# A change to a kernel

A Trainium2 kernel in Tile for eight cores. Each change is traced through the code before it is run; then its result is given, and at the end why.

## The inputs

From the reference program:

~~~python
D_MODEL = 1024
BATCH = 1
SEQ = 2048
DEPTH = 1
GRID_W = 64
CTX_LEN = 256
ROPE_THETA = 10000.0
Q_BLOCK = 128
EPS = 1e-6
MLA_HEADS = 6
MLA_NOPE = 64
MLA_ROPE = 32
MLA_V = 64
MLA_Q_RANK = 256
MLA_KV_RANK = 128
GQA_HEADS = 6
GQA_KV_HEADS = 2
GQA_HEAD_DIM = 64
CONV_WIDTH = 256
D_FF = 4 * D_MODEL
MLA_OUT = MLA_HEADS * MLA_V
GQA_OUT = GQA_HEADS * GQA_HEAD_DIM
MIX_WIDTH = MLA_OUT + GQA_OUT + CONV_WIDTH
GQA_KV_W = GQA_KV_HEADS * GQA_HEAD_DIM
KV_COLS = MLA_KV_RANK + MLA_ROPE + 2 * GQA_KV_W
Q_COLS = MLA_Q_RANK + GQA_HEADS * GQA_HEAD_DIM
IN_COLS = KV_COLS + Q_COLS + 3 * CONV_WIDTH
ALPHA = (2.0 * DEPTH) ** 0.25
BETA = (8.0 * DEPTH) ** -0.25
N_MOD = 6
kernel_name = "hybrid_mla_gqa_shortconv_dit_trunk"
_drawn_inputs = setup_float32
def setup_float32(seed: int = 0) -> dict:
    key = jax.random.key(0)
    ks = jax.random.split(key, 24)
    nrm = jax.random.normal
    f32 = jnp.float32
    d = D_MODEL
    return {
        "x": nrm(ks[0], (BATCH, SEQ, d), f32),
        "c": nrm(ks[1], (BATCH, d), f32),
        "ctx": nrm(ks[2], (BATCH, CTX_LEN, d), f32),
        "c_ctx": nrm(ks[3], (d,), f32),
        "w_ada": nrm(ks[4], (DEPTH, d, N_MOD * d), f32) * (0.5 * d ** -0.5),
        "b_ada": nrm(ks[5], (DEPTH, N_MOD * d), f32) * 0.01,
        "w_in": nrm(ks[6], (DEPTH, d, IN_COLS), f32) * d ** -0.5,
        "g_cq": 1.0 + 0.1 * nrm(ks[7], (DEPTH, MLA_Q_RANK), f32),
        "w_uq": nrm(ks[8], (DEPTH, MLA_Q_RANK, MLA_HEADS * (MLA_NOPE + MLA_ROPE)), f32) * MLA_Q_RANK ** -0.5,
        "g_ckv": 1.0 + 0.1 * nrm(ks[9], (DEPTH, MLA_KV_RANK), f32),
        "w_ukv": nrm(ks[10], (DEPTH, MLA_KV_RANK, MLA_HEADS * (MLA_NOPE + MLA_V)), f32) * MLA_KV_RANK ** -0.5,
        "g_qn": 1.0 + 0.1 * nrm(ks[11], (DEPTH, GQA_HEAD_DIM), f32),
        "g_kn": 1.0 + 0.1 * nrm(ks[12], (DEPTH, GQA_HEAD_DIM), f32),
        "w_conv": nrm(ks[13], (DEPTH, 3, CONV_WIDTH), f32) * 3.0 ** -0.5,
        "w_o": nrm(ks[14], (DEPTH, MIX_WIDTH, d), f32) * (BETA * MIX_WIDTH ** -0.5),
        "ln1_g": 1.0 + 0.1 * nrm(ks[15], (DEPTH, d), f32),
        "ln1_b": 0.02 * nrm(ks[16], (DEPTH, d), f32),
        "w_mlp1": nrm(ks[17], (DEPTH, d, D_FF), f32) * d ** -0.5,
        "w_mlp2": nrm(ks[18], (DEPTH, D_FF, d), f32) * (BETA * D_FF ** -0.5),
        "ln2_g": 1.0 + 0.1 * nrm(ks[19], (DEPTH, d), f32),
        "ln2_b": 0.02 * nrm(ks[20], (DEPTH, d), f32),
    }
def setup_float32(seed=0):
    import zlib
    import numpy as np
    out = dict(_drawn_inputs(seed))
    spreads = {}
    factors = {'ctx': 8.0,
     'c_ctx': 8.0,
     'b_ada': 6.302,
     'g_cq': 8.0,
     'w_uq': 7.373,
     'g_ckv': 8.0,
     'g_qn': 8.0,
     'g_kn': 8.0,
     'ln1_b': 2.875,
     'ln2_b': 2.957}
    for name, (base, spread) in spreads.items():
        noise = np.random.default_rng([zlib.crc32(name.encode()), seed]).standard_normal(out[name].shape)
        drawn = base * np.exp(spread * noise) if base else spread * noise
        out[name] = __import__('jax').numpy.asarray(drawn.astype(out[name].dtype))
    for name, factor in factors.items():
        out[name] = (out[name] * factor).astype(out[name].dtype)
    return out
def setup_inputs():
    return {k: jnp.asarray(v).astype(jnp.bfloat16) for k, v in setup_float32(0).items()}
~~~

## The kernel

This version passes the check below. Parts that the changes do not touch are left out, as marked.

~~~python
import numpy as np
import concourse.bass as bass
import concourse.tile as tile
from concourse import mybir
from concourse.libnrt import PhysicalAddress, get_dma_mask_from_physical, logical_to_physical_core_id
BF = mybir.dt.bfloat16
FH = mybir.dt.float16
F32 = mybir.dt.float32
ACT = mybir.ActivationFunctionType
ALU = mybir.AluOpType
AX = mybir.AxisListType
ALPHA = 2.0 ** 0.25
EPS = 1e-6
ET = mybir.EngineType
S = 2048
RG = [list(range(8))]
def input_shard_spec():
    ax = ("core_a", "core_b", "hbm")
    return {
        "x": (None, ax, None),
        "ctx": (None, ax, None),
        "c": (None, ax),
        "c_ctx": (ax,),
        "w_ada": (None, ax, None),
    }
def _tables():
    pos = np.arange(S)
    row, col = pos // 64, pos % 64
    def cs(dim):
        nf = dim // 4
        inv = 10000.0 ** (-np.arange(nf, dtype=np.float64) / nf)
        ang = np.concatenate([row[:, None] * inv, col[:, None] * inv], axis=-1)
        cos = np.repeat(np.cos(ang), 2, axis=1).T
        sin = np.repeat(np.sin(ang), 2, axis=1).T.copy()
        sin[0::2] *= -1.0
        return cos, sin
    c64, s64 = cs(64)
    c32, s32 = cs(32)
    g = np.stack([np.tile(c64, (2, 1)), np.tile(s64, (2, 1))], axis=1)
    m = np.stack([np.tile(c32, (4, 1)), np.tile(s32, (4, 1))], axis=1)
    return g.astype(np.float16), m.astype(np.float16)
def kernel(tc: tile.TileContext, ins: dict, outs: list) -> None:
# ... lines 43 to 55 left out
    pid = nc.sync.partition_id()
    pidv = nc.gpsimd.partition_id()
    from contextlib import ExitStack
    with ExitStack() as es:
        cp = es.enter_context(tc.sbuf_pool(name="const", bufs=1))
        big = es.enter_context(tc.sbuf_pool(name="big", bufs=1))
        wk = es.enter_context(tc.sbuf_pool(name="wk", bufs=2))
        ps = es.enter_context(tc.psum_pool(name="ps", bufs=1))
        def S1(shape, dt=F32, name="s1"):
            return ps.tile(shape, dt, tag="s1", bufs=2, name=name)
        def S2(shape, dt=F32, name="s2"):
            return ps.tile(shape, dt, tag="s2", bufs=3, name=name)
        def PV(shape, dt=F32, name="pv"):
            return ps.tile(shape, dt, tag="pv", bufs=1, name=name)
        M1 = cp.tile([128, 8, 32], F32, name="M1")
        M2 = cp.tile([128, 8, 32], F32, name="M2")
        KG = big.tile([128, 2, 2304], FH, tag="KG", name="KG")
        KT2 = [big.tile([128, 3, 2304], FH, tag=f"B{i + 1}", name=f"KT{i}") for i in range(2)]
        VG = big.tile([128, 8, 2, 130], FH, tag="VG", name="VG")
        VM = big.tile([128, 8, 2, 390], FH, tag="C", name="VM")
        VCGr = big.tile([32, 8, 130], FH, tag="VCGr", name="VCGr")
        VCMr = big.tile([32, 8, 390], FH, tag="VCMr", name="VCMr")
        HB = cp.tile([128, 10, 4], FH, name="HB")
        man = ExitStack()
        man.enter_context(tc.manual_schedule(engines={ET.PE, ET.Activation, ET.DVE, ET.Pool, ET.SP}))
        ccr = cp.tile([128, 2], BF, name="ccr")
        wada = big.tile([128, 6144], BF, tag="wada", name="wada")
        cstt = cp.tile([128, 3, 128], FH, name="cstt")
        ident = cstt[:, 0, :]
        swp = cstt[:, 1, :]
        xin = big.tile([128, 2, 1024], BF, tag="xin", name="xin")
        zin = big.tile([32, 1024], BF, tag="KTs", name="zin")
        winA = big.tile([128, 8, 1056], BF, tag="A1", name="winA")
        winB = big.tile([128, 8, 768], BF, tag="A2", name="winB")
        winv = ins["w_in"][0].rearrange("(j p) c -> p j c", p=128)
        prA = cp.tile([48, 128], BF, name="prA")
        prC = cp.tile([5, 128], BF, name="prC")
        prB = cp.tile([22, 128], BF, name="prB")
        rg = cp.tile([128, 2, 256], FH, name="rg")
        rm = cp.tile([128, 2, 256], FH, name="rm")
        wukv = cp.tile([128, 768], BF, name="wukv")
        wuq = cp.tile([128, 2, 576], BF, name="wuq")
        nc.scalar.dma_start(ccr[:, 1:2], ins["c_ctx"][:].unsqueeze(1))
        nc.scalar.preload_act_table_set("natural_log_exp_and_others")
        nc.scalar.dma_start(cstt[:], cst_d[:, :, :])
        nc.scalar.dma_start(zin[:], ins["ctx"][0])
        nc.sync.dma_start(ccr[:, 0:1], ins["c"][0, :].unsqueeze(1))
        nc.sync.dma_start(wada[:, 0:2048], ins["w_ada"][0][:, 0:2048])
        nc.sync.dma_start(xin[:], ins["x"][0].rearrange("(t p) d -> p t d", p=128))
        nc.sync.dma_start(prA[:], ins["b_ada"][0].rearrange("(r c) -> r c", c=128))
        nc.sync.dma_start(prC[0:1, :], ins["g_ckv"][:, :])
        nc.sync.dma_start(prC[1:2, 0:64], ins["g_kn"][:, :])
        nc.sync.dma_start(prC[1:2, 64:128], ins["g_kn"][:, :])
        nc.sync.dma_start(prC[2:3, 0:64], ins["g_qn"][:, :])
        w1v = ins["w_mlp1"][0].rearrange("(j p) c -> p j c", p=128)
        w2v = ins["w_mlp2"][0].rearrange("(j p) c -> p j c", p=128)
        warm = cp.tile([128, 512], BF, name="warm")
        nc.vector.memset(warm[:], 1.0)
        epsc = cp.tile([128, 2], F32, name="epsc")
        nc.vector.memset(epsc[:, 0:1], EPS)
        nc.vector.memset(epsc[:, 1:2], EPS / ALPHA ** 2)
        onesf = cp.tile([128, 128], BF, name="onesf")
        nc.vector.memset(onesf[:], 1.0)
        bonesf = cp.tile([128, 128], BF, name="bonesf")
# ... lines 120 to 124 left out
        CC = ccs.enter_context(tc.collective(
            replica_groups=RG,
            shared_outs=[M1[:], M2[:], KG[0:64], KT2[0][0:96], KT2[1][0:96], VG[:], VM[:], VCGr[:], VCMr[:], HB[:]], sems=8))
        def send(k, dst, src, pat):
            return CC.remote_dma_broadcast_einops(dst, src, remote_sem=CC.sems[k], repeat=pat)
        def heat(n):
            w = PV([128, 512], name="wm")
            for _ in range(n):
                nc.tensor.matmul(w[:], lhsT=warm[:, 0:128], rhs=warm[:], start=True, stop=True)
        sc = cp.tile([128, 2], F32, name="sc")
        nc.scalar.activation(sc[:], ccr[:], ACT.Exp, scale=-1.0)
        nc.vector.tensor_scalar(sc[:], sc[:], 1.0, None, op0=ALU.add)
        nc.vector.reciprocal(sc[:], sc[:])
        sh = cp.tile([128, 2], FH, name="sh")
        nc.vector.tensor_tensor(sh[:], sc[:], ccr[:], op=ALU.mult)
        heat(5)
        adp = PV([128, 16, 2], name="adp")
        for t in range(16):
            nc.tensor.matmul(adp[:, t, :], lhsT=wada[:, t * 128:(t + 1) * 128], rhs=sh[:], start=True, stop=True)
        heat(3)
        ads = cp.tile([128, 32], F32, name="ads")
        nc.vector.tensor_copy(ads[:], adp[:].rearrange("p t c -> p (t c)"))
        n = send(0, M1[:], ads[:], "R p f -> S p R f")
        CC.wait_inc(CC.sems[0], n, acquire=[M1[:]])
        nc.vector.memset(winA[0:1, 0, 128:130], 0.0)
        nc.sync.dma_start(winA[:, :, 128:416], winv[:, :, 128:416])
        nc.sync.dma_start(prC[2:3, 64:128], ins["g_qn"][:, :])
        nc.sync.dma_start(prC[3:5, :], ins["g_cq"][0].rearrange("(r c) -> r c", c=128))
        nc.sync.dma_start(rg[:], gtab_d[:, :, bass.ds(pid * 256, 256)])
        nc.sync.dma_start(winA[:, :, 672:1056], winv[:, :, 672:1056])
        nc.sync.dma_start(winA[:, :, 0:128], winv[:, :, 0:128])
# ... lines 156 to 159 left out
        identb = cp.tile([128, 128], BF, name="identb")
        nc.vector.tensor_copy(identb[:], ident)
        PAD16 = 33632256.0
        KTs = big.tile([96, 6, 288], FH, tag="KTs2", name="KTs")
        KGs = big.tile([64, 2, 288], FH, tag="KGs", name="KGs")
        VGs = big.tile([128, 2, 2, 65], FH, tag="VGs", name="VGs")
        VMs = big.tile([128, 2, 6, 65], FH, tag="VMs", name="VMs")
        VCGs = big.tile([32, 2, 65], FH, tag="VCGs", name="VCGs")
        VCMs = big.tile([32, 6, 65], FH, tag="VCMs", name="VCMs")
        QT = big.tile([128, 6, 256], FH, tag="QT", name="QT")
        QG = big.tile([128, 6, 256], FH, tag="QG", name="QG")
        AM = [cp.tile([128, 2, 128], FH, name=f"AM{i}") for i in range(2)]
# ... lines 172 to 179 left out
        def pad(e, K, r0):
            e.memset(K[r0:128].rearrange("p h c -> p (h c)").bitcast(F32), PAD16)
# ... lines 182 to 197 left out
        pT = cp.tile([128, 48], F32, name="pT")
        nc.vector.tensor_copy(pT[:], pps[:, 0:48])
        bT = pT[:, 0:48]
        nc.vector.tensor_scalar(pT[:, 8:16], pT[:, 8:16], 1.0, None, op0=ALU.add)
        heat(7)
        ppc = PV([128, 64], BF, name="ppc")
        nc.tensor.transpose(ppc[:, 0:5], prC[:], identb[0:5, 0:5])
        pC = cp.tile([128, 5], F32, name="pC")
        gqs = cp.tile([128, 3], F32, name="gqs")
        Mx = cp.tile([128, 16, 2], F32, name="Mx")
        nc.vector.tensor_reduce(Mx[:].rearrange("p t c -> p (t c)"), M1[:].rearrange("p r f -> p f r"), AX.X, ALU.add)
        nc.vector.tensor_tensor(Mx[:], Mx[:], bT[:, 0:16].unsqueeze(2).to_broadcast([128, 16, 2]), op=ALU.add)
        uT = big.tile([128, 8, 288], FH, tag="uT", name="uT")
        ct = wk.tile([128, 8, 32], F32, tag="t1", name="ct")
        JO = [0, 4, 1, 5, 2, 6, 3, 7]
        for j in JO:
            tp = tps[j // 4]
            jj = j % 4
            if j < 4:
                nc.vector.tensor_scalar(uT[:, j, 0:256], tp[:, jj, :], Mx[:, 8 + j, 0:1], Mx[:, j, 0:1], op0=ALU.mult, op1=ALU.add)
            else:
                nc.scalar.activation(uT[:, j, 0:256], tp[:, jj, :], ACT.Identity, scale=Mx[:, 8 + j, 0:1], bias=Mx[:, j, 0:1])
            if j == 0:
                nc.vector.tensor_tensor(ct[:], tpc[:], Mx[:, 8:16, 1:2].to_broadcast([128, 8, 32]), op=ALU.mult)
                nc.vector.tensor_tensor(uT[:, :, 256:288], ct[:], Mx[:, 0:8, 1:2].to_broadcast([128, 8, 32]), op=ALU.add)
        def proj(ps_ap, c0, n, rows=288):
            for k, j in enumerate(JO):
                l = winA[:, j, c0:c0 + n] if c0 < 1056 else winB[:, j, c0 - 1056:c0 - 1056 + n]
                nc.tensor.matmul(ps_ap, lhsT=l, rhs=uT[:, j, 0:rows], start=(k == 0), stop=(k == 7))
        def square(pp, rows):
            sq = wk.tile([128, rows], BF, tag="sq", bufs=3, name="sq")
            nc.scalar.activation(sq[:], pp, ACT.Square)
            return sq
        def stat(sqs, onesm, rows, mk):
            st = mk([128, rows], name="st")
            for i, sq in enumerate(sqs):
                nc.tensor.matmul(st[:], lhsT=onesm, rhs=sq[:], start=(i == 0), stop=(i == len(sqs) - 1))
            return st
        def rstd(st, n, rows):
            r = wk.tile([128, rows], F32, tag="rstd", bufs=3, name="rstd")
            nc.scalar.activation(r[:], st[:], ACT.Ln, scale=1.0 / n, bias=epsc[:, 0:1])
            nc.scalar.activation(r[:], r[:], ACT.Exp, scale=-0.5)
            return r
# ... lines 241 to 247 left out
        def vgt(t):
            nn = 128 if t < 2 else 32
            for j in range(8):
                nc.tensor.matmul(vg[0:nn, t, :], lhsT=uT[:, j, t * 128:t * 128 + nn], rhs=winA[:, j, 288:416], start=(j == 0), stop=(j == 7))
        def sendK(k, K, Ks):
            n1 = send(k, K[:, :, 0:2048].rearrange("p h (r c) -> p h r c", r=8), Ks[:, :, 0:256], "R p h f -> S p h R f")
            n2 = send(k, K[:, :, 2048:2304].rearrange("p h (r c) -> p h r c", r=8), Ks[:, :, 256:288], "R p h f -> S p h R f")
            CC.wait_inc(CC.sems[k], n1 + n2, acquire=[K])
        def sendV(k, V, Vs, VCr, VCs):
            n1 = send(k, V[:].rearrange("p r t c -> p r (t c)"), Vs[:].rearrange("p t h c -> p (t h c)"), "R p f -> S p R f")
            n2 = send(k, VCr[:], VCs[:].rearrange("p h c -> p (h c)"), "R p f -> S p R f")
            CC.wait_inc(CC.sems[k], n1 + n2, acquire=[V[:], VCr[:]])
        VCG = big.tile([128, 2, 130], FH, tag="VCG", name="VCG")
        VCM = big.tile([128, 2, 390], FH, tag="VCM", name="VCM")
# ... lines 262 to 265 left out
        def gq_proj(jj):
            if jj == 2:
                gqp[2] = S2([128, 256], name="gq2")[:]
            proj(gqp[jj], 672 + jj * 128, 128, rows=256)
            sqq.append(square(gqp[jj], 256))
        gqn = [None] * 3
        rq_ = [None] * 3
        def gq_fin(jj, st):
            rq_[jj] = rstd(st, 64, 256)
        def gq_nrm(jj):
            gqn[jj] = wk.tile([128, 256], FH, tag="gqn", bufs=2, name="gqn")
            nc.vector.scalar_tensor_tensor(gqn[jj][:], gqp[jj], gqs[:, 0:1], rq_[jj][:], op0=ALU.mult, op1=ALU.mult)
        def gq_rope(jj):
            rq = S2([128, 256], name="rq")
            nc.tensor.matmul(rq[:], lhsT=swp, rhs=gqn[jj][:], start=True, stop=True)
            t1 = wk.tile([128, 256], F32, tag="t1", name="t1")
            t2 = wk.tile([128, 256], F32, tag="t2", name="t2")
            nc.gpsimd.tensor_tensor(t1[:], gqn[jj][:], rg[:, 0, :], op=ALU.mult)
            nc.vector.tensor_tensor(t2[:], rq[:], rg[:, 1, :], op=ALU.mult)
            for i in range(2):
                q = slice(i * 64, i * 64 + 64)
                nc.vector.tensor_tensor(QG[0:64, jj * 2 + i, :], t1[q], t2[q], op=ALU.add)
# ... lines 288 to 290 left out
        gkn = wk.tile([128, 288], FH, tag="gkn", bufs=1, name="gkn")
        nc.vector.scalar_tensor_tensor(gkn[:], gk[:], pC[:, 1:2], r_g[:], op0=ALU.mult, op1=ALU.mult)
        vgt(0)
        st0 = stat([sqq[0]], bonesf[:], 256, S2)
        rot = PV([128, 256], name="rot")
        nc.tensor.matmul(rot[:], lhsT=swp, rhs=gkn[:, 0:256], start=True, stop=True)
        t1 = wk.tile([128, 256], F32, tag="t1", name="t1")
        t2 = wk.tile([128, 256], F32, tag="t2", name="t2")
# ... lines 299 to 312 left out
        vgt(2)
        st1 = stat([sqq[1]], bonesf[:], 256, PV)
        nc.scalar.copy(VCGs[:, :, 0:64], vg[0:32, 2, :].rearrange("p (h c) -> p h c", h=2))
        gq_fin(1, st1)
        nc.scalar.copy(VGs[:, :, :, 0:64], vg[:, 0:2, :].rearrange("p t (h c) -> p t h c", h=2))
        gq_rope(0)
# ... lines 319 to 321 left out
        nc.sync.dma_start(wada[:, 2048:6144], ins["w_ada"][0][:, 2048:6144])
        nc.sync.dma_start(prB[0:6, :], ins["w_conv"][0].rearrange("w (r c) -> (w r) c", c=128))
        nc.sync.dma_start(prB[6:14, :], ins["ln1_g"][0].rearrange("(r c) -> r c", c=128))
        nc.sync.dma_start(prB[14:22, :], ins["ln1_b"][0].rearrange("(r c) -> r c", c=128))
        gq_nrm(1)
        gq_proj(2)
        gq_rope(1)
        st2 = stat([sqq[2]], bonesf[:], 256, PV)
        gq_fin(2, st2)
        ck = S2([128, 288], name="ck")
        proj(ck[:], 0, 128)
        sqc = square(ck[:], 288)
        ckn = big.tile([128, 288], FH, tag="ckn", name="ckn")
        nc.scalar.copy(ckn[:], ck[:])
        pk = wk.tile([128, 288], FH, tag="pk", bufs=1, name="pk")
        kps = wk.tile([96, 288], FH, tag="kps", bufs=1, name="kps")
        kpr = wk.tile([96, 288], FH, tag="kpr", bufs=1, name="kpr")
        wuv = wukv[:].rearrange("p (h c) -> p h c", c=128)[:, :, 64:128]
        cqn = big.tile([128, 2, 256], FH, tag="cqn", name="cqn")
        X = {}
        def m_stat():
            stc = stat([sqc], onesf[:], 288, PV)
            X["rc"] = rstd(stc, 128, 288)
        def m_kp():
            kp = S2([128, 288], name="kp")
            for jj in range(2):
                for a in range(4):
                    nc.tensor.matmul(kp[32 * a:32 * a + 32, :], lhsT=winA[:, 2 * a + jj, 128:160], rhs=uT[:, 2 * a + jj, 0:288], start=(jj == 0), stop=(jj == 1))
            nc.scalar.copy(pk[:], kp[:])
        def m_ckn():
            nc.vector.scalar_tensor_tensor(ckn[:], ckn[:], pC[:, 0:1], X["rc"][:], op0=ALU.mult, op1=ALU.mult)
        def m_kpr():
            rot2 = PV([128, 256], name="rot2")
            kp2 = S2([128, 288], name="kp2")
            nc.tensor.matmul(kp2[64:96, :], lhsT=cstt[:, 2, 0:32], rhs=pk[:], start=True, stop=True)
            nc.tensor.matmul(rot2[64:96, :], lhsT=cstt[:, 2, 32:64], rhs=pk[:, 0:256], start=True, stop=True)
            nc.scalar.copy(kps[64:96], kp2[64:96, :])
            u1 = wk.tile([96, 256], F32, tag="t1", name="u1")
            u2 = wk.tile([96, 256], F32, tag="t2", name="u2")
            nc.gpsimd.tensor_tensor(u1[64:96], kps[64:96, 0:256], rm[64:96, 0, :], op=ALU.mult)
            nc.vector.tensor_tensor(u2[64:96], rot2[64:96, :], rm[64:96, 1, :], op=ALU.mult)
            nc.vector.tensor_tensor(kpr[64:96, 0:256], u1[64:96], u2[64:96], op=ALU.add)
            nc.scalar.copy(kpr[64:96, 256:288], kps[64:96, 256:288])
        def m_kn(h):
            kn = S2([128, 288], name="kn")
            for a in range(2):
                c = (h + a) * 128
                nc.tensor.matmul(kn[64 * a:64 * a + 64, :], lhsT=wukv[:, c:c + 64], rhs=ckn[:], start=True, stop=True)
            for a in range(2):
                nc.scalar.copy(KTs[0:64, h + a, :], kn[64 * a:64 * a + 64, :])
        def m_pe(i):
            nc.scalar.copy(KTs[64:96, 3 * i:3 * i + 3, :], kpr[64:96, :].unsqueeze(1).to_broadcast([32, 3, 288]))
            sendK(3 + 2 * i, KT2[i][0:96], KTs[:, 3 * i:3 * i + 3, :])
        def m_vp(t):
            nn = 128 if t < 2 else 32
            vp = S2([128, 6, 64], name="vp")
            nc.tensor.matmul(vp[0:nn], lhsT=ckn[:, t * 128:t * 128 + nn], rhs=wuv, start=True, stop=True)
            nc.scalar.copy(VMs[:, t, :, 0:64] if t < 2 else VCMs[:, :, 0:64], vp[0:nn])
        def m_v():
            sendV(4, VM, VMs, VCMr, VCMs)
            for i in range(4):
                nc.sync.dma_start(VCM[32 * i:32 * i + 32, :, :], VCMr[:].rearrange("p (t i) c -> p t i c", i=4)[:, :, i, :])
        def q_cq(i):
            cqp[i] = S2([128, 256], name="cq")[:]
            proj(cqp[i], 416 + i * 128, 128, rows=256)
            X["sq%d" % i] = square(cqp[i], 256)
            nc.scalar.copy(cqn[:, i, :], cqp[i])
        def q_stat():
            stq = stat([X["sq0"], X["sq1"]], onesf[:], 256, PV)
            X["rq"] = rstd(stq, 256, 256)
        def q_cqn():
            for i in range(2):
                nc.vector.scalar_tensor_tensor(cqn[:, i, :], cqn[:, i, :], gqs[:, 1 + i:2 + i], X["rq"][:], op0=ALU.mult, op1=ALU.mult)
        mixT = big.tile([128, 8, 256], FH, tag="mixT", name="mixT")
        prx = big.tile([128, 2, 258], FH, name="prx")
        pr = prx[:, :, 1:257]
        cbs = big.tile([128, 2, 256], FH, name="cbs")
        chs = [None, None]
        def conv_a(j):
            a = S2([128, 256], name="cva")
            proj(a[:], 1056 + j * 128, 128, rows=256)
            chs[j] = wk.tile([128, 256], FH, tag="sq", bufs=3, name="chs")
            nc.scalar.copy(chs[j][:], a[:])
        def conv_b(j):
            a = S2([128, 256], name="cvc")
            proj(a[:], 1568 + j * 128, 128, rows=256)
            nc.scalar.copy(pr[:, j, :], a[:])
            nc.gpsimd.tensor_tensor(pr[:, j, :], pr[:, j, :], chs[j][:], op=ALU.mult)
        def conv_c(j):
            b = S2([128, 256], name="cvb")
            proj(b[:], 1312 + j * 128, 128, rows=256)
            nc.scalar.copy(cbs[:, j, :], b[:])
        def halo():
            hal = cp.tile([128, 2, 2], FH, name="hal")
            nc.gpsimd.tensor_copy(hal[:, 0, :], pr[:, :, 0])
            nc.gpsimd.tensor_copy(hal[:, 1, :], pr[:, :, 255])
            n = send(7, HB[:, 1:9, :], hal[:].rearrange("p a b -> p (a b)"), "R p f -> S p R f")
            CC.wait_inc(CC.sems[7], n, acquire=[HB[:]])
        ad2 = {}
        def ada2(q):
            if q == 0:
                ad2["p"] = S2([128, 32], name="adp2")
                ad2["s"] = cp.tile([128, 32], F32, name="ads2")
            for t in range(q * 16, q * 16 + 16):
                nc.tensor.matmul(ad2["p"][:, t:t + 1], lhsT=wada[:, 2048 + t * 128:2048 + (t + 1) * 128], rhs=sh[:, 0:1], start=True, stop=True)
            if q == 1:
                nc.scalar.copy(ad2["s"][:], ad2["p"][:])
                n = send(6, M2[:], ad2["s"][:], "R p f -> S p R f")
                CC.wait_inc(CC.sems[6], n, acquire=[M2[:]])
        def mq(h):
            qp = S2([128, 256], name="qp")
            for i in range(2):
                for a in range(2):
                    c = (h + a) * 96
                    nc.tensor.matmul(qp[64 * a:64 * a + 64, :], lhsT=wuq[:, i, c:c + 64], rhs=cqn[:, i, :], start=(i == 0), stop=(i == 1))
            for a in range(2):
                nc.scalar.copy(QT[0:64, h + a, :], qp[64 * a:64 * a + 64, :])
        qr = {}
        def mq_pe(h, nh):
            qp = S2([128, 256], name="qpe")
            for i in range(2):
                for a in range(nh):
                    c = (h + a) * 96 + 64
                    nc.tensor.matmul(qp[32 * a:32 * a + 32, :], lhsT=wuq[:, i, c:c + 32], rhs=cqn[:, i, :], start=(i == 0), stop=(i == 1))
            qr[h] = wk.tile([128, 256], FH, tag="gqn", bufs=2, name="qr")
            nc.scalar.copy(qr[h][0:32 * nh], qp[0:32 * nh, :])
        def mq_rope(h, nh):
            n = 32 * nh
            rq = S2([128, 256], name="rqm")
            nc.tensor.matmul(rq[0:n, :], lhsT=swp[0:n, 0:n], rhs=qr[h][0:n, :], start=True, stop=True)
            t1 = wk.tile([128, 256], F32, tag="t1", name="t1")
            t2 = wk.tile([128, 256], F32, tag="t2", name="t2")
            nc.gpsimd.tensor_tensor(t1[0:n], qr[h][0:n, :], rm[0:n, 0, :], op=ALU.mult)
            nc.vector.tensor_tensor(t2[0:n], rq[0:n, :], rm[0:n, 1, :], op=ALU.mult)
            for a in range(nh):
                r = slice(32 * a, 32 * a + 32)
                nc.gpsimd.tensor_tensor(QT[64:96, h + a, :], t1[r], t2[r], op=ALU.add)
        W = {}
        def load(nm, tag, shape, src):
            W[nm] = big.tile(shape, BF, tag=tag, name=nm)
            nc.sync.dma_start(W[nm][:], src)
        pB = cp.tile([128, 22], F32, name="pB")
        def params2():
            pps2 = S2([128, 64], BF, name="pps2")
            nc.tensor.transpose(pps2[:, 0:22], prB[:], identb[0:22, 0:22])
            nc.scalar.copy(pB[:], pps2[:, 0:22])
        Mv = cp.tile([128, 32], F32, name="Mv")
        uA = cp.tile([128, 8], F32, name="uA")
        uB = cp.tile([128, 8], F32, name="uB")
        Mvh = cp.tile([128, 32], FH, name="Mvh")
        def mods():
            nc.gpsimd.tensor_tensor(M2[:, 0:4], M2[:, 0:4], M2[:, 4:8], op=ALU.add)
            nc.gpsimd.tensor_tensor(M2[:, 0:2], M2[:, 0:2], M2[:, 2:4], op=ALU.add)
            nc.gpsimd.tensor_tensor(Mv[:], M2[:, 0], M2[:, 1], op=ALU.add)
            nc.gpsimd.tensor_tensor(Mv[:], Mv[:], pT[:, 16:48], op=ALU.add)
            nc.gpsimd.tensor_copy(Mvh[:, 8:32], Mv[:, 8:32])
            nc.gpsimd.tensor_scalar(Mvh[:, 0:8], Mv[:, 0:8], 1.0 / ALPHA, None, op0=ALU.mult)
            t14 = cp.tile([128, 8], F32, name="t14")
            nc.gpsimd.tensor_scalar(t14[:], Mv[:, 16:24], 1.0, None, op0=ALU.add)
            nc.gpsimd.tensor_tensor(uA[:], t14[:], pB[:, 6:14], op=ALU.mult)
            nc.gpsimd.tensor_tensor(uB[:], t14[:], pB[:, 14:22], op=ALU.mult)
            nc.gpsimd.tensor_tensor(uB[:], uB[:], Mv[:, 8:16], op=ALU.add)
        rows = {}
        mrow = nc.dram_tensor("mrow", [2, 1024], FH)
        def bcrow(i, ci, nm):
            rows[nm] = big.tile([128, 1024], FH, tag=nm, name=nm)
            nc.sync.dma_start(mrow[i, :].rearrange("(j p) -> p j", p=128), Mvh[:, ci * 8:ci * 8 + 8])
            nc.sync.dma_start(rows[nm][:], mrow[i, :].partition_broadcast(128))
        def conv_pool():
            nc.gpsimd.tensor_copy(prx[:, :, 0], HB[:, bass.ds(pidv, 1), 2:4].rearrange("p o c -> p (o c)"))
            nc.gpsimd.tensor_copy(prx[:, :, 257], HB[:, bass.ds(pidv + 2, 1), 0:2].rearrange("p o c -> p (o c)"))
            for j in range(2):
                acc = wk.tile([128, 256], F32, tag="t1", name="acc")
                tmp = wk.tile([128, 256], F32, tag="t2", name="tmp")
                nc.gpsimd.tensor_scalar(acc[:], prx[:, j, 0:256], pB[:, j:j + 1], None, op0=ALU.mult)
                for w in range(1, 3):
                    nc.gpsimd.tensor_scalar(tmp[:], prx[:, j, w:w + 256], pB[:, 2 * w + j:2 * w + j + 1], None, op0=ALU.mult)
                    nc.gpsimd.tensor_tensor(acc[:], acc[:], tmp[:], op=ALU.add)
                nc.gpsimd.tensor_tensor(mixT[:, 6 + j, :], acc[:], cbs[:, j, :], op=ALU.mult)
        def fold(eng, w, a, row):
            eng.tensor_tensor(w[:, a, :].bitcast(FH), w[:, a, :], rows[row][:], op=ALU.mult)
        def load_early():
            load("wo", "A2", [128, 8, 1024], ins["w_o"][0].rearrange("(j p) c -> p j c", p=128))
        def load_ln():
            W["lnr"] = big.tile([128, 4, 1024], BF, tag="VCMr", name="lnr")
            for i, nm in enumerate(["ln1_g", "ln1_b", "ln2_g", "ln2_b"]):
                nc.sync.dma_start(W["lnr"][:, i, :], ins[nm][0].partition_broadcast(128))
            for i in range(2):
                nc.gpsimd.tensor_scalar(W["lnr"][:, i, :].bitcast(FH), W["lnr"][:, i, :], ALPHA, None, op0=ALU.mult)
        T = {}
        def at(step, f, *args):
            T.setdefault(step, []).append((f, args))
# ... lines 514 to 542 left out
        O = big.tile([128, 2, 768], FH, tag="uT", name="O")
        order = list(range(6, 12)) + list(range(6))
        def hd(h):
            if h >= 6:
                g = h - 6
                return QG, g, KG, g // 3, 64, VG, VCG, g // 3
            return QT, h, KT2[h // 3], h % 3, 96, VM, VCM, h
        mxs = {}
        dq = []
        def p1_chunk(n):
# ... lines 553 to 557 left out
            if c6 == 0:
                mxs[idx] = wk.tile([128, 2, 3], F32, tag="mx", bufs=3, name="mx")
# ... lines 560 to 565 left out
            if idx == 11 and c == 2:
                A = AM[t]
                nm = wk.tile([128, 2], F32, tag="nm", bufs=3, name="nm")
# ... lines 569 to 571 left out
            elif c6 == 5:
                A = AM[0 if kd == 64 else 1]
                nm = wk.tile([128, 2], F32, tag="nm", bufs=3, name="nm")
# ... lines 575 to 579 left out
        def p1_fin(idx):
            if idx >= 12:
                return
            Q, qi, K, ki, kd, _, _, _ = hd(order[idx])
            A = AM[0 if kd == 64 else 1]
            mt = S2([128, 2, 128], name="mt")
            for t in range(2):
                nc.tensor.matmul(mt[:, t, :], lhsT=A[:, t, :], rhs=ident, start=True, stop=True)
            nc.scalar.copy(Q[kd:kd + 2, qi, :], mt[kd:kd + 2].rearrange("p t c -> p (t c)"))
        def p1_fin11(t):
            mt = S2([128, 128], name="mt")
            nc.tensor.matmul(mt[:], lhsT=AM[t][:, t, :], rhs=ident, start=True, stop=True)
            nc.scalar.copy(QT[96:98, order[11], t * 128:(t + 1) * 128], mt[96:98, :])
        LEAD = 9
        NS = 12
        Ps = {}
        pvs = {}
        def pv_group(idx, g):
# ... lines 598 to 602 left out
            P = Ps[idx]
# ... lines 604 to 608 left out
            if g == 8:
                pe = wk.tile([128, 2, 65], F32, tag="pe", name="pe")
                nc.scalar.copy(pe[:], pv[:])
                rc = wk.tile([128, 2], F32, tag="rc", name="rc")
                dq.append(lambda: nc.vector.reciprocal(rc[:], pe[:, :, 64]))
                def onorm():
                    for t in range(2):
                        nc.vector.tensor_scalar(O[:, t, h * 64:h * 64 + 64], pe[:, t, 0:64], rc[:, t:t + 1], None, op0=ALU.mult)
                dq.append(onorm)
        def tail_pair(j):
            tp = S2([128, 256], FH, name="tpo")
            for t in range(2):
                nc.tensor.transpose(tp[:, t * 128:(t + 1) * 128], O[:, t, j * 128:(j + 1) * 128], ident)
            nc.scalar.copy(mixT[:, j, :], tp[:])
        jorder = [6, 7, 3, 4, 5, 0, 1, 2]
        X["u2T"] = big.tile([128, 8, 256], FH, tag="KTs2", name="u2T")
        ys = []
        mvs = [wk.tile([128, 4], F32, tag="bmv", name="bmv") for t in range(2)]
        zns = [big.tile([128, 1024], FH, tag="zn%d" % t, name="zn") for t in range(2)]
        def y_new(t):
            ys.append(S1([128, 1024], name="y"))
        def y_part(t, c, k):
            cs_ = slice(c * 512, (c + 1) * 512)
            if k == 0:
                nc.tensor.matmul(ys[t][:, cs_], lhsT=identb[:], rhs=xin[:, t, cs_], start=True, stop=False)
            else:
                j = jorder[k - 1]
                nc.tensor.matmul(ys[t][:, cs_], lhsT=mixT[:, j, t * 128:(t + 1) * 128], rhs=W["wo"][:, j, cs_].bitcast(FH), start=False, stop=(k == 8))
        def stats(y, mv, st, ec):
            nc.vector.bn_aggr(mv[:, 0:2], st[:])
            nc.scalar.activation(mv[:, 2:3], mv[:, 1:2], ACT.Ln, bias=epsc[:, ec:ec + 1])
            nc.scalar.activation(mv[:, 3:4], mv[:, 2:3], ACT.Exp, scale=-0.5)
        def norm_v(t):
            for c in range(2):
                cs_ = slice(c * 512, (c + 1) * 512)
                nc.vector.tensor_scalar(zns[t][:, cs_], ys[t][:, cs_], mvs[t][:, 0:1], mvs[t][:, 3:4], op0=ALU.subtract, op1=ALU.mult)
        def norm(t, y, mv, dst):
            nc.vector.scalar_tensor_tensor(mv[:, 2:3], mv[:, 0:1], -1.0, mv[:, 3:4], op0=ALU.mult, op1=ALU.mult)
            nc.vector.tensor_scalar(dst[0], y[:, 0:512], mv[:, 0:1], mv[:, 3:4], op0=ALU.subtract, op1=ALU.mult)
            nc.scalar.activation(dst[1], y[:, 512:1024], ACT.Identity, scale=mv[:, 3:4], bias=mv[:, 2:3])
        def ustage(t, halves=(0, 1)):
            q = slice(t * 128, (t + 1) * 128)
            for half in halves:
                tp = S2([128, 4, 128], FH, name="tpu")
                for jj in range(4):
                    j = half * 4 + jj
                    nc.tensor.transpose(tp[:, jj, :], zns[t][:, j * 128:(j + 1) * 128], ident)
                for jj in range(4):
                    j = half * 4 + jj
                    if half:
                        nc.scalar.activation(X["u2T"][:, j, q], tp[:, jj, :], ACT.Identity, scale=uA[:, j:j + 1], bias=uB[:, j:j + 1])
                    else:
                        nc.vector.tensor_scalar(X["u2T"][:, j, q], tp[:, jj, :], uA[:, j:j + 1], uB[:, j:j + 1], op0=ALU.mult, op1=ALU.add)
        def axrow(t):
            nc.gpsimd.tensor_tensor(X["ax1"][:, t, :], zns[t][:], W["lnr"][:, 0, :].bitcast(FH), op=ALU.mult)
            nc.gpsimd.tensor_tensor(X["ax1"][:, t, :], X["ax1"][:, t, :], W["lnr"][:, 1, :].bitcast(FH), op=ALU.add)
        def mlp1(f, q0, qn):
            wt = W["w1q%d" % (f // 8)]
            fo = (f % 8) * 128
            hp = S2([128, 256], name="hp")
            for j in range(8):
                nc.tensor.matmul(hp[:, 0:qn], lhsT=wt[:, j, fo:fo + 128], rhs=X["u2T"][:, j, q0:q0 + qn], start=(j == 0), stop=(j == 7))
            rl = wk.tile([128, 256], BF, tag="rl", bufs=3, name="rl")
            nc.scalar.activation(rl[:, 0:qn], hp[:, 0:qn], ACT.Relu)
            if qn == 128 and q0 == 0 and f >= 2:
                nc.scalar.activation(X["rT"][f // 16][:, f % 16, 0:128], rl[:, 0:128], ACT.Square)
                return
            nc.vector.tensor_tensor(X["rT"][f // 16][:, f % 16, q0:q0 + qn], rl[:, 0:qn], rl[:, 0:qn], op=ALU.mult)
        def bns(t):
            st = wk.tile([128, 2, 6], F32, tag="bst", name="bst")
            for c in range(2):
                nc.vector.bn_stats(st[:, c, :], ys[t][:, c * 512:(c + 1) * 512])
            return st
        TS = [(t, i, list(range(4 * g, min(4 * g + 4, 18)))) for t in range(2) for i in (10, 11) for g in range(5)]
        def tail_step(n):
            if n >= len(TS):
                return
            t, i, kts = TS[n]
            Q, qi, K, ki, kd, _, _, _ = hd(order[i])
            if t == 0 and kts[0] == 0:
                Ps[i] = big.tile([128, 18, 256], FH, tag="P", bufs=2, name="P")
            s = S2([128, 4, 128], name="sT")
            for e, kt in enumerate(kts):
                nc.tensor.matmul(s[:, e, :], lhsT=K[:, ki, kt * 128:(kt + 1) * 128], rhs=Q[:, qi, t * 128:(t + 1) * 128], start=True, stop=True)
            nc.scalar.activation(Ps[i][:, kts[0]:kts[-1] + 1, t * 128:(t + 1) * 128], s[:, 0:len(kts), :], ACT.Exp)
        def tail_pv(n):
# ... lines 695 to 705 left out
            if kts[-1] == 17:
                rc = wk.tile([128, 2], F32, tag="rc", name="rc")
                nc.vector.reciprocal(rc[:, 0:1], pv[:, 64:65])
                nc.vector.tensor_scalar(O[:, t, h * 64:h * 64 + 64], pv[:, 0:64], rc[:, 0:1], None, op0=ALU.mult)
        def tail_tile(j, t, cpy=nc.vector.tensor_copy):
            tp = S2([128, 128], FH, name="tpo")
            nc.tensor.transpose(tp[:], O[:, t, j * 128:(j + 1) * 128], ident)
            cpy(mixT[:, j, t * 128:(t + 1) * 128], tp[:])
        if True:
            PRO = {
# ... lines 716 to 731 left out
            for step in range(10 * 9 + 2):
# ... lines 733 to 735 left out
                if idx < 10:
                    h = order[idx]
                    Q, qi, K, ki, kd, _, _, _ = hd(h)
                    if g == 0:
                        Ps[idx] = big.tile([128, 18, 256], FH, tag="P", bufs=2, name="P")
# ... lines 741 to 761 left out
            yq = [(t, c, k) for t in range(2) for k in range(8) for c in range(2)]
            for n in range(2, 22):
# ... lines 764 to 775 left out
                if n >= 3:
                    for _ in range(2):
                        if yq and (yq[0][0] == 0 or n >= 14):
                            y_part(*yq.pop(0))
                if n == 9:
                    tail_pair(order[8] // 2)
                if n == 13:
                    tail_tile(2, 0)
                if n == 14:
                    y_part(0, 0, 8)
                    y_part(0, 1, 8)
                    st0 = bns(0)
                    nc.vector.bn_aggr(mvs[0][:, 0:2], st0[:])
                if n == 17:
                    nc.scalar.activation(mvs[0][:, 2:3], mvs[0][:, 1:2], ACT.Ln, bias=epsc[:, 1:2])
                    nc.scalar.activation(mvs[0][:, 3:4], mvs[0][:, 2:3], ACT.Exp, scale=-0.5)
                    norm_v(0)
            while yq:
                y_part(*yq.pop(0))
        load("w1q2", "C", [128, 8, 1024], w1v[:, :, 2048:3072])
        load("w1q3", "B2", [128, 8, 1024], w1v[:, :, 3072:4096])
        X["ax1"] = big.tile([128, 2, 1024], FH, tag="QT", name="ax1")
        X["rT"] = [big.tile([128, 16, 256], BF, tag="P", bufs=2, name="rT") for _ in range(2)]
# ... lines 799 to 802 left out
        y_part(1, 0, 8)
        y_part(1, 1, 8)
        st1 = wk.tile([128, 2, 6], F32, tag="bst", name="bst")
        nc.vector.bn_stats(st1[:, 0, :], ys[1][:, 0:512])
        mlp1(0, 0, 128)
        nc.vector.bn_stats(st1[:, 1, :], ys[1][:, 512:1024])
        nc.vector.bn_aggr(mvs[1][:, 0:2], st1[:])
        mlp1(1, 0, 128)
        mlp1(2, 0, 128)
        nc.scalar.activation(mvs[1][:, 2:3], mvs[1][:, 1:2], ACT.Ln, bias=epsc[:, 1:2])
        nc.scalar.activation(mvs[1][:, 3:4], mvs[1][:, 2:3], ACT.Exp, scale=-0.5)
        mlp1(3, 0, 128)
        norm_v(1)
# ... lines 816 to 837 left out
        OUTs = big.tile([128, 2, 1024], BF, tag="mixT", name="OUTs")
        OUTr = [big.tile([128, 8, 1024], BF, tag=g, name="OUTr") for g in ("C", "B2")]
        zf = big.tile([128, 1024], F32, tag="xin", name="zf")
        for t in range(2):
            y = S1([128, 1024], name="y2")
            st = wk.tile([128, 4, 6], F32, tag="bst", name="bst")
            mv = wk.tile([128, 4], F32, tag="bmv", name="bmv")
# ... lines 845 to 860 left out
            def zg(lo, hi):
                nc.vector.scalar_tensor_tensor(zf[:, lo:hi], zf[:, lo:hi], mv[:, 0:1], W["lnr"][:, 2, lo:hi], op0=ALU.subtract, op1=ALU.mult)
            def zo(lo, hi):
                nc.vector.scalar_tensor_tensor(OUTs[:, t, lo:hi], zf[:, lo:hi], mv[:, 3:4], W["lnr"][:, 3, lo:hi], op0=ALU.mult, op1=ALU.add)
# ... lines 865 to 888 left out
        PC = [slice(256 * k, 256 * k + 256) for k in range(4)]
        with tc.collective(replica_groups=RG, shared_outs=[OUTr[1][:]], sems=4) as cl:
            for arm in tc.SwitchCoreId([ET.Pool, ET.SP, ET.Activation], n=128):
# ... lines 892 to 898 left out
                else:
# ... lines 900 to 904 left out
                    for c, cs_ in enumerate(PC):
                        cl.wait_inc(cl.sems[c], tot, acquire=[OUTr[1][:, 1:8, cs_]])
                        e = nc.sync if c % 2 else nc.scalar
                        e.dma_start(ov[1][:, 0, cs_], OUTs[:, 1, cs_])
# ... lines 909 to 911 left out
~~~

## The check

Each version is built for the chip and then run in the instruction-level simulator with its race detector on. The run must end, and the outputs must be finite and agree with the reference within bounds. A version can fail by a data race, a semaphore race, a deadlock, NaN or inf, wrong values, a read of memory that it has not written, or a refusal by the build. The simulator fills memory that was never written with NaN and refuses most reads of bytes that still belong to an earlier tile. Tile gives a tile its slot at its first write; tiles of one tag take their slots in the order in which the code first writes them, while other ready work may be reordered; a deadlock over slots is found when the kernel is built.

## Change 1, to the kernel above

~~~diff
--- before.py
+++ after.py
@@ -19,9 +19,6 @@
     return {
         "x": (None, ax, None),
         "ctx": (None, ax, None),
-        "c": (None, ax),
-        "c_ctx": (ax,),
-        "w_ada": (None, ax, None),
     }
 def _tables():
     pos = np.arange(S)
@@ -67,8 +64,8 @@
             return ps.tile(shape, dt, tag="s2", bufs=3, name=name)
         def PV(shape, dt=F32, name="pv"):
             return ps.tile(shape, dt, tag="pv", bufs=1, name=name)
-        M1 = cp.tile([128, 8, 32], F32, name="M1")
-        M2 = cp.tile([128, 8, 32], F32, name="M2")
+        M1 = cp.tile([128, 8, 4], F32, name="M1")
+        M2 = cp.tile([128, 8, 4], F32, name="M2")
         KG = big.tile([128, 2, 2304], FH, tag="KG", name="KG")
         KT2 = [big.tile([128, 3, 2304], FH, tag=f"B{i + 1}", name=f"KT{i}") for i in range(2)]
         VG = big.tile([128, 8, 2, 130], FH, tag="VG", name="VG")
@@ -78,8 +75,8 @@
         HB = cp.tile([128, 10, 4], FH, name="HB")
         man = ExitStack()
         man.enter_context(tc.manual_schedule(engines={ET.PE, ET.Activation, ET.DVE, ET.Pool, ET.SP}))
-        ccr = cp.tile([128, 2], BF, name="ccr")
-        wada = big.tile([128, 6144], BF, tag="wada", name="wada")
+        ccr = cp.tile([128, 8, 2], BF, name="ccr")
+        wada = big.tile([128, 8, 768], BF, tag="wada", name="wada")
         cstt = cp.tile([128, 3, 128], FH, name="cstt")
         ident = cstt[:, 0, :]
         swp = cstt[:, 1, :]
@@ -95,12 +92,13 @@
         rm = cp.tile([128, 2, 256], FH, name="rm")
         wukv = cp.tile([128, 768], BF, name="wukv")
         wuq = cp.tile([128, 2, 576], BF, name="wuq")
-        nc.scalar.dma_start(ccr[:, 1:2], ins["c_ctx"][:].unsqueeze(1))
+        nc.scalar.dma_start(ccr[:, :, 1], ins["c_ctx"][:].rearrange("(j p) -> p j", p=128))
         nc.scalar.preload_act_table_set("natural_log_exp_and_others")
         nc.scalar.dma_start(cstt[:], cst_d[:, :, :])
         nc.scalar.dma_start(zin[:], ins["ctx"][0])
-        nc.sync.dma_start(ccr[:, 0:1], ins["c"][0, :].unsqueeze(1))
-        nc.sync.dma_start(wada[:, 0:2048], ins["w_ada"][0][:, 0:2048])
+        nc.sync.dma_start(ccr[:, :, 0], ins["c"][0].rearrange("(j p) -> p j", p=128))
+        adv = ins["w_ada"][0].rearrange("(j p) c -> p j c", p=128)
+        nc.sync.dma_start(wada[:, :, 0:256], adv[:, :, bass.ds(pid * 256, 256)])
         nc.sync.dma_start(xin[:], ins["x"][0].rearrange("(t p) d -> p t d", p=128))
         nc.sync.dma_start(prA[:], ins["b_ada"][0].rearrange("(r c) -> r c", c=128))
         nc.sync.dma_start(prC[0:1, :], ins["g_ckv"][:, :])
@@ -131,18 +129,19 @@
             w = PV([128, 512], name="wm")
             for _ in range(n):
                 nc.tensor.matmul(w[:], lhsT=warm[:, 0:128], rhs=warm[:], start=True, stop=True)
-        sc = cp.tile([128, 2], F32, name="sc")
+        sc = cp.tile([128, 8, 2], F32, name="sc")
         nc.scalar.activation(sc[:], ccr[:], ACT.Exp, scale=-1.0)
         nc.vector.tensor_scalar(sc[:], sc[:], 1.0, None, op0=ALU.add)
         nc.vector.reciprocal(sc[:], sc[:])
-        sh = cp.tile([128, 2], FH, name="sh")
+        sh = cp.tile([128, 8, 2], FH, name="sh")
         nc.vector.tensor_tensor(sh[:], sc[:], ccr[:], op=ALU.mult)
         heat(5)
-        adp = PV([128, 16, 2], name="adp")
-        for t in range(16):
-            nc.tensor.matmul(adp[:, t, :], lhsT=wada[:, t * 128:(t + 1) * 128], rhs=sh[:], start=True, stop=True)
+        adp = PV([128, 2, 2], name="adp")
+        for t in range(2):
+            for j in range(8):
+                nc.tensor.matmul(adp[:, t, :], lhsT=wada[:, j, t * 128:(t + 1) * 128], rhs=sh[:, j, :], start=(j == 0), stop=(j == 7))
         heat(3)
-        ads = cp.tile([128, 32], F32, name="ads")
+        ads = cp.tile([128, 4], F32, name="ads")
         nc.vector.tensor_copy(ads[:], adp[:].rearrange("p t c -> p (t c)"))
         n = send(0, M1[:], ads[:], "R p f -> S p R f")
         CC.wait_inc(CC.sems[0], n, acquire=[M1[:]])
@@ -205,8 +204,7 @@
         pC = cp.tile([128, 5], F32, name="pC")
         gqs = cp.tile([128, 3], F32, name="gqs")
         Mx = cp.tile([128, 16, 2], F32, name="Mx")
-        nc.vector.tensor_reduce(Mx[:].rearrange("p t c -> p (t c)"), M1[:].rearrange("p r f -> p f r"), AX.X, ALU.add)
-        nc.vector.tensor_tensor(Mx[:], Mx[:], bT[:, 0:16].unsqueeze(2).to_broadcast([128, 16, 2]), op=ALU.add)
+        nc.vector.tensor_tensor(Mx[:], M1[:].rearrange("p r (t c) -> p (r t) c", c=2), bT[:, 0:16].unsqueeze(2).to_broadcast([128, 16, 2]), op=ALU.add)
         uT = big.tile([128, 8, 288], FH, tag="uT", name="uT")
         ct = wk.tile([128, 8, 32], F32, tag="t1", name="ct")
         JO = [0, 4, 1, 5, 2, 6, 3, 7]
@@ -319,7 +317,7 @@
         sendV(2, VG, VGs, VCGr, VCGs)
         for i in range(4):
             nc.sync.dma_start(VCG[32 * i:32 * i + 32, :, :], VCGr[:].rearrange("p (t i) c -> p t i c", i=4)[:, :, i, :])
-        nc.sync.dma_start(wada[:, 2048:6144], ins["w_ada"][0][:, 2048:6144])
+        nc.sync.dma_start(wada[:, :, 256:768], adv[:, :, bass.ds(pid * 512 + 2048, 512)])
         nc.sync.dma_start(prB[0:6, :], ins["w_conv"][0].rearrange("w (r c) -> (w r) c", c=128))
         nc.sync.dma_start(prB[6:14, :], ins["ln1_g"][0].rearrange("(r c) -> r c", c=128))
         nc.sync.dma_start(prB[14:22, :], ins["ln1_b"][0].rearrange("(r c) -> r c", c=128))
@@ -420,10 +418,11 @@
         ad2 = {}
         def ada2(q):
             if q == 0:
-                ad2["p"] = S2([128, 32], name="adp2")
-                ad2["s"] = cp.tile([128, 32], F32, name="ads2")
-            for t in range(q * 16, q * 16 + 16):
-                nc.tensor.matmul(ad2["p"][:, t:t + 1], lhsT=wada[:, 2048 + t * 128:2048 + (t + 1) * 128], rhs=sh[:, 0:1], start=True, stop=True)
+                ad2["p"] = S2([128, 4], name="adp2")
+                ad2["s"] = cp.tile([128, 4], F32, name="ads2")
+            for t in range(q * 2, q * 2 + 2):
+                for j in range(8):
+                    nc.tensor.matmul(ad2["p"][:, t:t + 1], lhsT=wada[:, j, 256 + t * 128:256 + (t + 1) * 128], rhs=sh[:, j, 0:1], start=(j == 0), stop=(j == 7))
             if q == 1:
                 nc.scalar.copy(ad2["s"][:], ad2["p"][:])
                 n = send(6, M2[:], ad2["s"][:], "R p f -> S p R f")
@@ -470,10 +469,7 @@
         uB = cp.tile([128, 8], F32, name="uB")
         Mvh = cp.tile([128, 32], FH, name="Mvh")
         def mods():
-            nc.gpsimd.tensor_tensor(M2[:, 0:4], M2[:, 0:4], M2[:, 4:8], op=ALU.add)
-            nc.gpsimd.tensor_tensor(M2[:, 0:2], M2[:, 0:2], M2[:, 2:4], op=ALU.add)
-            nc.gpsimd.tensor_tensor(Mv[:], M2[:, 0], M2[:, 1], op=ALU.add)
-            nc.gpsimd.tensor_tensor(Mv[:], Mv[:], pT[:, 16:48], op=ALU.add)
+            nc.gpsimd.tensor_tensor(Mv[:], M2[:].rearrange("p r t -> p (r t)"), pT[:, 16:48], op=ALU.add)
             nc.gpsimd.tensor_copy(Mvh[:, 8:32], Mv[:, 8:32])
             nc.gpsimd.tensor_scalar(Mvh[:, 0:8], Mv[:, 0:8], 1.0 / ALPHA, None, op0=ALU.mult)
             t14 = cp.tile([128, 8], F32, name="t14")
@@ -629,23 +625,10 @@
             ys.append(S1([128, 1024], name="y"))
         def y_part(t, c, k):
             cs_ = slice(c * 512, (c + 1) * 512)
-            if k == 0:
-                nc.tensor.matmul(ys[t][:, cs_], lhsT=identb[:], rhs=xin[:, t, cs_], start=True, stop=False)
-            else:
-                j = jorder[k - 1]
-                nc.tensor.matmul(ys[t][:, cs_], lhsT=mixT[:, j, t * 128:(t + 1) * 128], rhs=W["wo"][:, j, cs_].bitcast(FH), start=False, stop=(k == 8))
-        def stats(y, mv, st, ec):
-            nc.vector.bn_aggr(mv[:, 0:2], st[:])
-            nc.scalar.activation(mv[:, 2:3], mv[:, 1:2], ACT.Ln, bias=epsc[:, ec:ec + 1])
-            nc.scalar.activation(mv[:, 3:4], mv[:, 2:3], ACT.Exp, scale=-0.5)
+            j = jorder[k]
+            nc.tensor.matmul(ys[t][:, cs_], lhsT=mixT[:, j, t * 128:(t + 1) * 128], rhs=W["wo"][:, j, cs_].bitcast(FH), start=(k == 0), stop=(k == 7))
         def norm_v(t):
-            for c in range(2):
-                cs_ = slice(c * 512, (c + 1) * 512)
-                nc.vector.tensor_scalar(zns[t][:, cs_], ys[t][:, cs_], mvs[t][:, 0:1], mvs[t][:, 3:4], op0=ALU.subtract, op1=ALU.mult)
-        def norm(t, y, mv, dst):
-            nc.vector.scalar_tensor_tensor(mv[:, 2:3], mv[:, 0:1], -1.0, mv[:, 3:4], op0=ALU.mult, op1=ALU.mult)
-            nc.vector.tensor_scalar(dst[0], y[:, 0:512], mv[:, 0:1], mv[:, 3:4], op0=ALU.subtract, op1=ALU.mult)
-            nc.scalar.activation(dst[1], y[:, 512:1024], ACT.Identity, scale=mv[:, 3:4], bias=mv[:, 2:3])
+            nc.vector.tensor_scalar(zns[t][:], zns[t][:], mvs[t][:, 0:1], mvs[t][:, 3:4], op0=ALU.subtract, op1=ALU.mult)
         def ustage(t, halves=(0, 1)):
             q = slice(t * 128, (t + 1) * 128)
             for half in halves:
@@ -674,11 +657,10 @@
                 nc.scalar.activation(X["rT"][f // 16][:, f % 16, 0:128], rl[:, 0:128], ACT.Square)
                 return
             nc.vector.tensor_tensor(X["rT"][f // 16][:, f % 16, q0:q0 + qn], rl[:, 0:qn], rl[:, 0:qn], op=ALU.mult)
-        def bns(t):
-            st = wk.tile([128, 2, 6], F32, tag="bst", name="bst")
-            for c in range(2):
-                nc.vector.bn_stats(st[:, c, :], ys[t][:, c * 512:(c + 1) * 512])
-            return st
+        def zstat(t, c, st):
+            cs_ = slice(c * 512, (c + 1) * 512)
+            nc.vector.tensor_tensor(zns[t][:, cs_], ys[t][:, cs_], xin[:, t, cs_], op=ALU.add)
+            nc.vector.bn_stats(st[:, c, :], zns[t][:, cs_])
         TS = [(t, i, list(range(4 * g, min(4 * g + 4, 18)))) for t in range(2) for i in (10, 11) for g in range(5)]
         def tail_step(n):
             if n >= len(TS):
@@ -759,7 +741,7 @@
                 if g == 3 and idx >= 3 and idx % 2 == 1:
                     tail_pair(order[idx - 3] // 2)
             assert not pend, pend
-            yq = [(t, c, k) for t in range(2) for k in range(8) for c in range(2)]
+            yq = [(t, c, k) for t in range(2) for k in range(7) for c in range(2)]
             for n in range(2, 22):
                 tail_step(n)
                 if n == 2:
@@ -782,11 +764,14 @@
                 if n == 13:
                     tail_tile(2, 0)
                 if n == 14:
-                    y_part(0, 0, 8)
-                    y_part(0, 1, 8)
-                    st0 = bns(0)
+                    y_part(0, 0, 7)
+                    y_part(0, 1, 7)
+                    st0 = wk.tile([128, 2, 6], F32, tag="bst", name="bst")
+                    zstat(0, 0, st0)
+                if n == 16:
+                    zstat(0, 1, st0)
                     nc.vector.bn_aggr(mvs[0][:, 0:2], st0[:])
-                if n == 17:
+                if n == 19:
                     nc.scalar.activation(mvs[0][:, 2:3], mvs[0][:, 1:2], ACT.Ln, bias=epsc[:, 1:2])
                     nc.scalar.activation(mvs[0][:, 3:4], mvs[0][:, 2:3], ACT.Exp, scale=-0.5)
                     norm_v(0)
@@ -800,12 +785,12 @@
         tail_tile(2, 1, nc.scalar.copy)
         ustage(0, (1,))
         axrow(0)
-        y_part(1, 0, 8)
-        y_part(1, 1, 8)
+        y_part(1, 0, 7)
+        y_part(1, 1, 7)
         st1 = wk.tile([128, 2, 6], F32, tag="bst", name="bst")
-        nc.vector.bn_stats(st1[:, 0, :], ys[1][:, 0:512])
+        zstat(1, 0, st1)
         mlp1(0, 0, 128)
-        nc.vector.bn_stats(st1[:, 1, :], ys[1][:, 512:1024])
+        zstat(1, 1, st1)
         nc.vector.bn_aggr(mvs[1][:, 0:2], st1[:])
         mlp1(1, 0, 128)
         mlp1(2, 0, 128)
~~~

### Trace

1. The hunks in order.
 - `input_shard_spec`: `c`, `c_ctx` and `w_ada` become whole on every core.
 - `M1`, `M2`: [128,8,32] to [128,8,4] F32.
 - `ccr` [128,8,2], `wada` [128,8,768] (same bytes); new load patterns, with `pid` offsets.
 - `sc`, `sh` [128,8,2]; `adp` [128,2,2] in tag `pv`, accumulating over j; `ads` [128,4]; send 0 on `CC.sems[0]`.
 - `Mx` comes from one add over `M1`, without a reduce.
 - Second `wada` load; `ada2` with 4 columns in tag `s2`, send 6; `mods` with one add.
 - `y_part`: the identity matmul goes, k runs 0..7; `stats` and `norm` are removed; `norm_v` works in place on `zns`.
 - `bns` replaced by `zstat` (`ys` + `xin` into `zns`, `bn_stats` on `zns`).
 - `yq` uses `range(7)`; n == 14, 16, 19 carry the statistics; the t = 1 tail uses k = 7.

2. Do the input loads cover the right elements? `c` has 1024 entries, and "(j p) -> p j" gives ccr[p, j, 0] = c[128j+p]. `adv` has the same (j p) split of the rows, so contraction row 128j+p meets `sh[p, j]`. Column ranges: `pid*256` for pid 0, 3, 7 gives 0, 768, 1792, ending at 2048. `pid*512+2048` gives 2048, 3584, 5632, ending at 6144. Every column is covered once, in bounds. `pid` is read on `nc.sync`, which issues both loads. The two `ccr` loads write interleaved but disjoint 2-byte elements. Closed.

3. First modulation matmuls. For t = 0, j = 0..7 runs with start at j = 0 and stop at j = 7, and only then t = 1. The groups are sequential in one bank. The Trainium skill's PSUM page says that `first_mm` clears bits over the bank and not data, so the finished t = 0 columns survive t = 1's start. `wada[:, j, t*128:(t+1)*128]` reaches column 255 of the loaded 0:256. Closed.

4. Does slot order in `M1` matter now? Before, the eight slots were summed; now slot r must hold column tiles 2r and 2r+1. The send "R p f -> S p R f" is also used for `HB[:, 1:9, :]`, and `conv_pool` reads `HB[:, bass.ds(pidv, 1), 2:4]` as the left neighbour, which needs slot = partition id. "p r (t c) -> p (r t) c" has r step 4, t step 2, so (r t) merges to step 2 over 16. r = 7, t = 1 is tile 15, matching `bT[:, 15]`. For `M2`, r = 7, t = 3 gives 31, matching `pT[:, 47]`. Both reads come after the `wait_inc` with acquire. Closed by the `HB` indexing.

5. `ada2`: q = 0 does t = 0, 1 and q = 1 does t = 2, 3. The last lhsT slice is 256+384 to 768, within the second load. The q = 1 starts clear only bits of finished columns, and `nc.scalar.copy` follows at q == 1. All four columns are written before it. Closed.

6. `zstat` operands: `ys` is the one PSUM input, `xin` is SBUF bf16, and the output is fp16 SBUF, so VectorE's limit of one PSUM tensor holds. `bn_stats` then reads bytes written by the line above it. The in-place `norm_v` has equal source and destination addresses. `xin` now lives until `zstat(1, 1, st1)`; its tag is next taken by `zf`, whose code stands later. The residual formerly added by `identb` is now added here with the same factor 1. fp16 rounding of values of order one is small. `stats`, `norm` and `bns` have no printed caller left; lines 845 to 860 and 865 to 888 are left out and not judged.

7. Now the renumbering of `y_part`. With `jorder = [6, 7, 3, 4, 5, 0, 1, 2]`, the old k = 1..8 mapped to `jorder[k-1]`; the new k = 0..7 maps to `jorder[k]`. The chain for one t starts at j = 6 and stops at j = 2 (k == 7). All eight j are covered. As a sum this is right. The question left is when each j is popped.

8. Pop timing. `if n >= 3` pops two entries per n, and `yq` alternates c inside k, so each n handles one k for t = 0.
 - Old: n = 3 was k = 0 (identity), n = 4 j = 6, n = 5 j = 7, n = 6 j = 3, n = 7 j = 4, n = 8 j = 5, n = 9 j = 0, n = 10 j = 1.
 - New: n = 3 j = 6, n = 4 j = 7, n = 5 j = 3, n = 6 j = 4, n = 7 j = 5, n = 8 j = 0, n = 9 j = 1.
 The identity step gave one n of delay, and it is gone. Everything moves one n earlier.

9. Who writes `mixT[:, j, :]`, and when?
 - j = 6, 7: `conv_pool`, placed in a schedule partly left out.
 - `if g == 3 and idx >= 3 and idx % 2 == 1: tail_pair(order[idx - 3] // 2)`: `order` is 6..11 then 0..5. idx 3 gives 6//2 = 3; idx 5 gives 4; idx 7 gives 5; idx 9 gives order[6]//2 = 0. idx 11 does not occur in `range(10 * 9 + 2)`.
 - j = 1: `if n == 9: tail_pair(order[8] // 2)`, with order[8] = 2, so `tail_pair(1)`.
 - j = 2: `tail_tile(2, 0)` at n = 13 and `tail_tile(2, 1, ...)` later.
 Thus j = 0 is ready before the n loop, and the printed writer of j = 1 is the n == 9 line.

10. Within n = 9 the code order is: the `if n >= 3` block pops (0, 0, 6) and (0, 1, 6), and only afterwards comes `if n == 9: tail_pair(order[8] // 2)`. Both popped calls take `j = jorder[6]` = 1 and issue matmuls with `lhsT=mixT[:, 1, 0:128]`. The copy `nc.scalar.copy(mixT[:, j, :], tp[:])` for j = 1 stands later. Does the pop condition hold the entry back? `yq[0][0] == 0` is true for t = 0, so it does not. Can dependency tracking put the copy first? The read is traced before the write, so it can only become a write-after-read, which makes the copy wait for the matmul.

11. What do those bytes hold? `mixT` is first written for j = 6, 7, 3, 4, 5, 0, and its tag is taken again only by `OUTs`, at the end. No printed line writes the j = 1 region earlier. The matmul therefore reads never-written SBUF, filled with NaN, on every schedule. Lines 764 to 775 are left out and not guessed at.

12. Remaining places. At n = 14, `y_part(0, c, 7)` uses j = 2, after n = 13's `tail_tile(2, 0)`. For t = 1, k = 0..6 runs at n = 14..20, after `tail_pair(1)`; `y_part(1, c, 7)` follows `tail_tile(2, 1, ...)`. `zstat(0, ...)` at n = 14 and 16 follows the final k = 7 matmuls, and `norm_v(0)` at n = 19 follows the aggregate. These are in order.

13. Weighing: the modulation rewrite closes on covered columns and on rank-indexed slots, and the residual move closes on operands. The one fault is certain in code order: at n = 9 the t = 0 output projection reads `mixT[:, 1, 0:128]` one block before `tail_pair(1)` writes it. The forecast is a read of never-written memory.

Verdict before the run: it reads memory that it has not written, or goes out of bounds (chance of passing: 4 in 100).

### Result

The version read memory that it had not written, or went out of bounds.

~~~text
concourse.bass_interp.WorkerFailure: Worker process crashed during simulation: 1 (exit code 1), 2 (exit code 1), 4 (exit code 1), 5 (exit code 1), 6 (exit code 1), 7 (exit code 1), 8 (exit code 1)
Worker 1 raised RuntimeError: Attempt to read data for sbuf tensor mixT_452 (id: 79) accessed memory that's uninitialized
(The other workers' errors are in this exception's `raised`, and on stderr.)
~~~

## Trying a fix

Step 10 found this fault: the uninitialized read of `mixT_452` that worker 1 reports fits the j = 1 read at n = 9, ahead of `tail_pair(1)`. Opening the pops at n = 4 puts j = 1 at n = 10 and leaves the writer where it stands.

~~~diff
--- before.py
+++ after.py
@@ -756,5 +756,5 @@
                 if n == 3:
                     y_new(1)
-                if n >= 3:
+                if n >= 4:
                     for _ in range(2):
                         if yq and (yq[0][0] == 0 or n >= 14):
~~~

For t = 0 the 14 entries now run at n = 4 to 10, so each j is read at its step before the change, and j = 1 follows its copy. The t = 1 entries still run at n = 14 to 20 and leave none over. No tile is added. What weighs against it is a second fault that the first one hid, in the modulation sends, in `zstat`, or in a line left out. Chance of passing: 90 in 100.

The patched version passed the check.

The run confirms that opening the pops at n = 4 cures the fault: j = 1 is read after its copy is traced. The patched version was not run on a chip. The whole change stays; given up is the chance for projection matmuls at n = 3, and the other t = 0 entries wait one n with j = 1. Placing the `if n == 9:` block above the pops would also put writer before reader.

## Why change 1 failed

The deciding rule is that dependencies follow code order: a read traced before its write cannot wait for that write. It comes from the way Tile tracks accesses as the code issues them. The identity entry at the head of `yq` had protected the old kernel by delaying every j by one n. A chip would be harmed as well: the output projection would take unrelated bytes for j = 1 (not run).

The trace in hindsight. The forecast was right, and steps 8 to 10, which decided it, hold. Recounted too: `pid*512+2048` for pid 7 starts at 5632 and ends at 6144, and t = 1 takes n = 14 to 20 for its 14 entries. The patched version, which differs in one line, passed the check and so settles there the doubts on the `M1` and `M2` slots, `zstat` in fp16 and the longer life of `xin`. Steps 6 and 11 left lines 845 to 860, 865 to 888 and 764 to 775 unjudged.

To carry over. When an entry is removed from the head of a hand-paced work list, recount at which loop trip each remaining entry is popped, and check that the writer of its operand, fixed to a trip number, still stands before that pop in code order.
